# A change to a kernel

A Trainium2 kernel in raw Bass. Each change is traced through the code before it is run; then its result is given, and at the end why.

## The inputs

From the reference program:

~~~python
D_MODEL = 1024
BATCH = 1
SEQ = 256
DEPTH = 1
NSA_HEADS = 8
NSA_KV_HEADS = 2
NSA_HEAD_DIM = 64
CMP_BLOCK = 32
CMP_STRIDE = 16
CMP_HIDDEN = 256
SEL_BLOCK = 64
SEL_TOPK = 8
WINDOW = 512
Q_BLOCK = 64
FORCE_BONUS = 1e4
GLA_HEADS = 4
GLA_KEY_DIM = 64
GLA_VAL_DIM = 128
GLA_CHUNK = 64
GLA_GATE_RANK = 16
GLA_TAU = 16.0
ROPE_THETA = 500000.0
ROPE_DIM = NSA_HEAD_DIM // 4
N_EXPERTS = 32
TOP_K = 4
D_FF = 1024
SWIGLU_LIMIT = 7.0
SWIGLU_ALPHA = 1.702
EXPERT_BLOCK = 256
EPS = 1e-6
NEG_INF = -1e30
NSA_WIDTH = NSA_HEADS * NSA_HEAD_DIM
NSA_KV_WIDTH = NSA_KV_HEADS * NSA_HEAD_DIM
GLA_KEY_WIDTH = GLA_HEADS * GLA_KEY_DIM
GLA_WIDTH = GLA_HEADS * GLA_VAL_DIM
IN_SIZES = (NSA_WIDTH, NSA_KV_WIDTH, NSA_KV_WIDTH, NSA_KV_WIDTH, NSA_KV_WIDTH, NSA_KV_WIDTH, NSA_KV_WIDTH,
            NSA_HEADS * 3, GLA_KEY_WIDTH, GLA_KEY_WIDTH, GLA_WIDTH, GLA_GATE_RANK, GLA_WIDTH)
IN_WIDTH = sum(IN_SIZES)
kernel_name = 'hybrid_nsa_gla_moe_block'
~~~

The reference program's inputs, by name, type and shape:

~~~text
x: float32 [1, 256, 1024]
positions: int32 [1, 256]
norm1_g: float32 [1, 1024]
w_in: float32 [1, 1024, 2856]
nsa_q_norm_g: float32 [1, 64]
nsa_k_norm_g: float32 [1, 3, 64]
cmp_pos_k: float32 [1, 32, 64]
cmp_w1_k: float32 [1, 2048, 256]
cmp_w2_k: float32 [1, 256, 64]
cmp_pos_v: float32 [1, 32, 64]
cmp_w1_v: float32 [1, 2048, 256]
cmp_w2_v: float32 [1, 256, 64]
gla_w_gate: float32 [1, 16, 256]
gla_b_gate: float32 [1, 256]
gla_norm_g: float32 [1, 128]
w_out: float32 [1, 1024, 1024]
norm2_g: float32 [1, 1024]
w_router: float32 [1, 1024, 32]
b_router: float32 [1, 32]
w_gate_up: float32 [1, 32, 1024, 2048]
b_gate_up: float32 [1, 32, 2048]
w_down: float32 [1, 32, 1024, 1024]
b_down: float32 [1, 32, 1024]
~~~

## The kernel

This version passes the check below. Parts that the changes do not touch are left out, as marked.

~~~python
import math
import numpy as np
import concourse.bass as bass
from concourse import mybir
from contextlib import ExitStack
F32 = mybir.dt.float32
I32 = mybir.dt.int32
ALU = mybir.AluOpType
ACT = mybir.ActivationFunctionType
AX = mybir.AxisListType
P = 128
S, D = 256, 1024
NT = S // P
DK = D // P
DH = 64
HKV, G = 2, 4
HQ = HKV * G
NCMP, CST, CBL = 15, 16, 32
HID = 256
HKO = 32
NCW = HKO + NCMP
GH, DV, CH = 4, 128, 64
RANK = 16
GTAU = 16.0
E, TOPK, FF = 32, 4, 1024
# ... lines 26 to 32 left out
PROJ = [("w", 1024, 280), ("kv", 512, 512), ("q", 0, 512), ("gqk", 1304, 512), ("gv", 1816, 512), ("gr", 2344, 512)]
# ... lines 34 to 42 left out
GROUPS = [-(-(E * (r + 1) - FIRST - LAST) // NSTEP) for r in range(ROUNDS)]
# ... lines 44 to 47 left out
UP_PIECES = 2
UP_K, DN_K = DK // UP_PIECES, DK
ROWW = 2 * FF
PARTS = {5: ("part0", 3), 6: ("part1", 1), 7: ("stage6", 3), 8: ("part3", 1), 9: ("down0", 2), 10: ("part0", 6), 11: ("part1", 2),
         12: ("part2", 1)}
ALL_PARTS = (6, 2, 1, 1)
FQ = DN_K // 2
# ... lines 55 to 63 stand in the diff
PI32 = 3.1415925
RSQRT_SEED = 1597463007.0
def heads_of(u):
# ... lines 67 to 69 left out
def decoder_layer(nc, x, positions, norm1_g, w_in, nsa_q_norm_g, nsa_k_norm_g, cmp_pos_k, cmp_w1_k, cmp_w2_k,
                  cmp_pos_v, cmp_w1_v, cmp_w2_v, gla_w_gate, gla_b_gate, gla_norm_g, w_out, norm2_g,
                  w_router, b_router, w_gate_up, b_gate_up, w_down, b_down, out):
    ctx = ExitStack()
    with ctx:
        place = [(nc.sbuf_base + 31) // 32 * 32]
        def at(name, shape, dt, offset):
            return nc.alloc_sbuf_tensor_at(name, shape, dt, offset=offset)
        def sb(name, shape, dt=F32):
            words = int(np.prod(shape[1:]))
            t = at(name, shape, dt, place[0])
            place[0] += (words * 4 + 31) // 32 * 32
            return t
        stage_at = place[0]
        stage = [sb(f"stage{i}", [P, SLOTW]) for i in range(NSLOT)]
        ident = sb("ident", [P, P])
        ones = sb("ones", [P, P])
# ... lines 87 to 90 left out
        bias_t = sb("bias_t", [P, 2 * FF // P, E])
# ... lines 92 to 98 left out
        extra = sb("extra", [P, SLOTW])
        spare = [place[0] + 4 * SLOTW * i for i in range(NRING - NSLOT - 1)]
        stage += [at(f"stage{NSLOT + i}", [P, SLOTW], F32, o) for i, o in enumerate(spare)]
# ... lines 102 to 108 stand in the diff
        hidt = sb("hidt", [P, 2, CH + NCW])
        qrt = sb("qrt", [P, G, S])
        assert place[0] <= spare[1]
# ... lines 112 to 114 left out
        sta = sb("sta", [P, 2, 3, DV])
        assert place[0] <= spare[2]
        place[0] = spare[2]
        pb_at = place[0]
# ... lines 119 to 128 left out
        gv = sb("gv", [P, NT, 512])
        gr = sb("gr", [P, NT, 512])
        stage.append(at(f"stage{NRING - 1}", [P, SLOTW], F32, a_at))
# ... lines 132 to 134 left out
        pairs = [at(f"pair{q}", [P, 2 * SLOTW], F32, slot_at[a]) for q, (a, b) in enumerate(PAIRS)]
        wrt = sb("wrt", [P, DK, E])
        brt = sb("brt", [P, E])
# ... lines 138 to 151 left out
        pgw = sb("pgw", [P, NT, 2, CAP])
        pgt = sb("pgt", [P, S])
        assert place[0] <= nc.sbuf_usable_end
# ... lines 155 to 161 stand in the diff
        glag = sb("glag", [P, DV])
        wgate = sb("wgate", [RANK + 1, 256])
        glrt = sb("glrt", [RANK + 1, S])
        w2 = sb("w2", [P, 2, 2, DH])
        cmask = sb("cmask", [P, 256])
# ... lines 167 to 173 stand in the diff
        kcq = sb("kcq", [NCW, DH])
        vcs = sb("vcs", [NCW, DH])
        poss = sb("poss", [P, NT], I32)
# ... lines 177 to 179 left out
        posl = sb("posl", [16, 2, P])
        post = sb("post", [P, 2, 16])
        kct = sb("kct", [P, NCMP])
# ... lines 183 to 189 stand in the diff
        pcs = at("pcs", [P, NT, G, DH], F32, pb_at)
        sgr = at("sgr", [P, NT, 512], F32, shared)
        ot = at("ot", [P, DK, S], F32, a_at)
        gsq = at("gsq", [P, 2, 512], F32, shared + 4096)
        x1t = at("x1t", [P, DK, S], F32, b_at)
# ... lines 195 to 201 stand in the diff
        def stc(*shape):
            n = int(np.prod(shape))
            v = st[:, st_used[0]:st_used[0] + n]
# ... lines 205 to 210 left out
        ms_x, rs_x, nw_x, rq_x = stc(NT), stc(NT), stc(NT), stc(NT)
# ... lines 212 to 219 left out
        lg, lgm = stc(NT, E + TOPK), stc(NT, E + TOPK)
        top, msk, gate, lgr = stc(NT, 8), stc(NT, E), stc(NT, E), stc(NT, E)
        gsum, ntop = stc(NT), stc(NT)
        s = {n: ctx.enter_context(nc.semaphore("s_" + n)) for n in (
            "xin0 xin1 w_low grows1 grows g1_full g1t xt_full xt ms_x rsx proj_full proj small const act dve rope sin "
            "late rows_full gains glrw glrt_full glrt bias decay_full absz loga bexp dec qd qdt_full qdt at_full ats "
            "u_full sta sgr grg o_full gsq glaout kx_full kx post_full post tb h_full sigh hid ht_full hidt "
# ... lines 227 to 260 left out
        def bc(ap, n):
            return ap.unsqueeze(len(ap.shape)).to_broadcast(list(ap.shape) + [n])
# ... lines 263 to 280 left out
        def _(sp):
# ... lines 282 to 284 left out
            for i in range(NF):
                if i >= NSLOT:
                    front_used(sp, i - NSLOT)
                if i < NP:
                    name, c0, width = PROJ[i]
# ... lines 290 to 410 left out
        def _(pool):
            c = [0]
            def step(ins):
                c[0] += 1
                ins.then_inc(s["const"], 1)
                pool.wait_ge(s["const"], c[0])
            def select(t, compare_op, fill, base, pattern, mult):
                step(nc.gpsimd.affine_select(out=t, in_=t, compare_op=compare_op, fill=fill, base=base,
                                             pattern=pattern, channel_multiplier=mult))
            step(nc.gpsimd.memset(ident[:], 0.0))
            select(ident[:], ALU.not_equal, 1.0, 0, [[-1, P]], 1)
            pool.dma_start(grows2[:], norm2_g[0].rearrange("(j q) -> j q", j=UP_PIECES)).then_inc(s["grows"], 16)
            step(nc.gpsimd.memset(glrt[:], 1.0))
            step(nc.gpsimd.memset(ones[:], 1.0))
            small = [
# ... lines 426 to 439 stand in the diff
                (wrt[:].rearrange("p (j i) e -> p j (i e)", i=UP_K), w_router[0].rearrange("(j p i) e -> p j (i e)", p=P, i=UP_K)),
            ] + [(bdn[r * E:(r + 1) * E, :], b_down[0][:, 512 * (r % 2):512 * (r % 2) + 512]) for r in range(4)]
            assert len(small) == N_SMALL and len(late) == N_LATE
            pool.wait_ge(s["stage0"], 16)
            pool.wait_ge(s["ms_x"], 2)
            for dst, src in small:
                pool.dma_start(dst, src, allow_slow_non_contiguous=True).then_inc(s["small"], 16)
            for dst, src in late:
                pool.dma_start(dst, src, allow_slow_non_contiguous=True).then_inc(s["late"], 16)
# ... lines 449 to 457 stand in the diff
            step(nc.gpsimd.memset(cmask[:], 0.0))
            select(cmask[:], ALU.is_ge, NEG, P, [[-1, 2 * P]], 1)
            step(nc.gpsimd.memset(mc01[:], 1.0))
            select(mc01[:], ALU.is_ge, 0.0, 1 - CBL, [[P, NT], [-CST, NCMP]], 1)
            step(nc.gpsimd.memset(stri[:], 1.0))
            select(stri[:], ALU.is_gt, 0.0, 0, [[1, P]], -1)
            step(nc.gpsimd.iota(iota_i[:], [[1, CAP]], base=1, channel_multiplier=0))
            assert c[0] == N_CONST, c[0]
        @block.scalar
        def _(act):
# ... lines 468 to 472 left out
            def evac(n):
                name, ti = PROJ[n // NT][0], n % NT
                b = banks[PROJ_BANKS[n]]
                def scaled(dst, src):
                    return nc.scalar.activation(dst, src, ACT.Copy, scale=rs_x[:, ti:ti + 1])
# ... lines 478 to 489 left out
                else:
                    last = scaled({"gv": gv, "gr": gr}[name][:, ti, :], b[:, 0:512])
                last.then_inc(s["proj"], 1)
            def exps(u):
# ... lines 494 to 496 left out
                for h in range(HKV):
                    for n in range(heads_of(u) // HKV):
                        v = pb[:, u % 2, h, n * keys:(n + 1) * keys]
                        c = h * (heads_of(u) // HKV) + n
                        nc.scalar.activation(v, v, ACT.Exp, bias=smax[:, u, c:c + 1], scale=SCALE,
                                             accum_out=sden[:, u, c:c + 1]).then_inc(s["pexp"], 1)
            def evac_pt(u):
                if u:
                    act.wait_ge(s["pv_full"], u)
                for h in range(HKV):
                    act.wait_ge(s["pt_full"], HKV * u + h + 1)
                    nc.scalar.copy(pt[:, h, :], banks[2 + h][:]).then_inc(s["pts"], 1)
# ... lines 509 to 516 left out
            evac(0)
            evac(1)
            evac(2)
            act.wait_ge(s["const"], 3)
# ... lines 521 to 528 stand in the diff
            act.wait_ge(s["absz"], 1)
            link(nc.scalar.activation(en[:], en[:], ACT.Exp, scale=-1.0))
            nc.scalar.activation(en[:], en[:], ACT.Ln, bias=1.0).then_inc(s["absz"], 1)
            act.wait_ge(s["rope"], 1)
            nc.scalar.activation(rope[:, 2, :, :], rope[:, 0, :, :], ACT.Sin)
            nc.scalar.activation(rope[:, 3, :, :], rope[:, 0, :, :], ACT.Sin, scale=0.5).then_inc(s["sin"], 1)
# ... lines 535 to 537 left out
            for i in range(2):
                for h in range(HKV):
                    nc.scalar.copy(kx[i * DH:(i + 1) * DH, :, h, :], kvt[h * DH:(h + 1) * DH, :, :, i])\
                        .then_inc(s["kx"], 1)
            act.wait_ge(s["post_full"], 1)
            nc.scalar.copy(post[:], banks[0][:, 256:288].rearrange("p (c k) -> p c k", c=2)).then_inc(s["post"], 1)
            evac(5)
            act.wait_ge(s["decay_full"], 2)
# ... lines 546 to 554 stand in the diff
            nc.scalar.activation(gsig, gt[:, :, 0:24], ACT.Tanh, scale=0.5).then_inc(s["gsg"], 1)
            for ti in range(NT):
                act.wait_ge(s["qt_full"], ti + 1)
                nc.scalar.copy(qt[:, :, ti * P:(ti + 1) * P], banks[4 + ti][:].rearrange("p (g t) -> p g t", g=G))\
                    .then_inc(s["qt"], 1)
            act.wait_ge(s["h_full"], 2)
            for r in (0, CH):
                nc.scalar.activation(hid[r:r + NCW, :], banks[3][r:r + NCW, 0:HID], ACT.Tanh, scale=0.5)\
                    .then_inc(s["sigh"], 1)
            for ti in range(NT):
                act.wait_ge(s["qr_full"], ti + 1)
                nc.scalar.copy(qrt[:, :, ti * P:(ti + 1) * P], banks[1 + ti][:].rearrange("p (g t) -> p g t", g=G))\
                    .then_inc(s["qrt"], 1)
            act.wait_ge(s["qr_full"], 3)
            nc.scalar.copy(kst[:], banks[4][:].rearrange("p (b t) -> p b t", b=2)).then_inc(s["qrt"], 1)
            exps(0)
            act.wait_ge(s["ht_full"], 1)
            nc.scalar.copy(hidt[:], banks[5][:, 0:2 * (CH + NCW)].rearrange("p (k n) -> p k n", k=2)).then_inc(s["hidt"], 1)
# ... lines 573 to 577 left out
            nc.scalar.copy(kct[0:DH, :], banks[5][0:DH, 384:384 + NCMP])
            nc.scalar.copy(kct[DH:P, :], banks[5][0:DH, 384 + HKO:384 + NCW]).then_inc(s["kct"], 1)
            evac(8)
            for n, t in enumerate((qdt, kdt)):
                act.wait_ge(s["qdt_full"], n + 1)
                nc.scalar.copy(t[:], banks[2 + n][:].rearrange("p (h t) -> p h t", h=2)).then_inc(s["qdt"], 1)
# ... lines 584 to 594 left out
            nc.scalar.activation(sgr[:], gr[:], ACT.Tanh, scale=0.5).then_inc(s["sgr"], 1)
            act.wait_ge(s["csub"], 1)
            for h in range(HKV):
                v = pcs[:, :, :, h * HKO:h * HKO + NCMP]
                nc.scalar.activation(v, v, ACT.Exp, scale=SCALE).then_inc(s["cexp"], 1)
            evac_pt(5)
            act.wait_ge(s["pv_full"], 6)
            for ti in range(NT):
                act.wait_ge(s["pct_full"], ti + 1)
                nc.scalar.copy(pt[0:DH, ti, :], banks[2 + ti][0:DH, :]).then_inc(s["pct"], 1)
# ... lines 605 to 622 left out
            def root(ti):
                act.wait_ge(s["sd"], 2 * ti + 1)
                nc.scalar.activation(sd_y[:, ti:ti + 1], ms2[:, ti, 1:2], ACT.Sqrt, scale=1.0 / D,
                                     bias=half_y[:, ti:ti + 1]).then_inc(s["sd"], 1)
# ... lines 627 to 646 left out
            nc.scalar.activation(gate, lgr, ACT.Exp).then_inc(s["gexp"], 1)
            for half, b in enumerate((x_bank, banks[6])):
                act.wait_ge(s["xfill"], half + 1)
                nc.scalar.copy(xg[:, 256 * half:256 * (half + 1)], b[:, 0:256]).then_inc(s["xg_first"], 1)
            def glu_out(c, g=None):
                consumed(act, c, g)
                nc.scalar.copy(gu[:, 0, :].rearrange("p (i q) -> p q i", i=FQ),
                               up_banks[0][:].rearrange("p (q i) -> p q i", i=FQ)).then_inc(s["gu_hi"], 1)
            def down_out(c, g=None):
                consumed(act, c, g)
                nc.scalar.copy(ys[:], down_bank[:]).then_inc(s["ys"], 1)
            def rows_out(n):
                act.wait_ge(s["xfill"], n + 2)
                nc.scalar.copy(xg[:], x_bank[:]).then_inc(s["xrows"], 1)
            def slots_out(n):
                act.wait_ge(s["slots"], n + 1)
                nc.scalar.copy(pgt[:], x_bank[:, 0:S]).then_inc(s["pgt"], 1)
            def gate_of(n):
                act.wait_ge(s["clamp"], 2 * n + 1)
                nc.scalar.activation(sig[:], glu[:], ACT.Sigmoid, scale=ALPHA).then_inc(s["sigm"], 1)
            def step(n, it, g=None):
                glu_out(piece(n, 1), g)
                rows_out(it + 1)
                down_out(piece(n, 2), g)
                slots_out(it - 1)
                gate_of(it)
# ... lines 673 to 675 left out
            nc.scalar.copy(gtt[:], banks[6][:, 0:S]).then_inc(s["gtt"], 1)
# ... lines 677 to 694 left out
            for half in range(2):
                cols = slice(S * half, S * (half + 1))
                act.wait_ge(s["down_last"], half + 1)
                nc.scalar.copy(ys[:, cols], up_banks[half][:, 0:S]).then_inc(s["ys"], 1)
                for ti in range(NT):
                    act.wait_ge(s["comb"], last_step * NT + (half * NT + ti + 1))
                    nc.scalar.copy(yout[:, ti, cols], banks[2 * ti][:, cols]).then_inc(s["yout_act"], 1)
        @block.vector
        def _(dve):
# ... lines 704 to 724 left out
            def slots_of(n):
                if n == 1:
                    return iota_f[:].unsqueeze(1).to_broadcast([P, NT, CAP])
                return iota_f[:].unsqueeze(1).unsqueeze(1).to_broadcast([P, NT, 2, CAP])
            def one_hot(it):
                V.tensor_tensor(onehot[:], slots_of(1), place_of(posm, it, 1), ALU.is_equal).then_inc(s["oh"], 1)
                dve.wait_ge(s["oh"], it)
                V.tensor_tensor(onehot[:], onehot[:], bc(rs_y[:], CAP), ALU.mult).then_inc(s["onehot"], 1)
            def rows_in(n):
                dve.wait_ge(s["xturn"], n)
                V.tensor_tensor(xs[:].rearrange("p (b c) n -> p b c n", b=2),
                                x_bank[:].rearrange("p (c b n) -> p b c n", c=4, b=2),
                                bc(gt2[:, DK:2 * DK].rearrange("p (b c) -> p b c", b=2), CAP), ALU.mult)\
                    .then_inc(s["xs"], 1)
            def first_rows_in():
                for half, b in enumerate((x_bank, banks[6])):
                    c = slice(2 * half, 2 * (half + 1))
                    dve.wait_ge(s["xt_first"], half + 1)
                    V.tensor_tensor(xs[:].rearrange("p (b c) n -> p b c n", b=2)[:, :, c, :],
                                    b[:, 0:256].rearrange("p (c b n) -> p b c n", c=2, b=2),
                                    bc(gt2[:, DK:2 * DK].rearrange("p (b c) -> p b c", b=2)[:, :, c], CAP), ALU.mult)\
# ... lines 746 to 749 left out
            for q in range(4):
                dve.wait_ge(s["xt_full"], q + 1)
                ti, half = q // 2, q % 2
                V.tensor_tensor(xt[:, 4 * half:4 * half + 4, ti * P:(ti + 1) * P],
                                banks[q][:].rearrange("p (k t) -> p k t", k=4),
                                bc(gt2[:, 4 * half:4 * half + 4], P), ALU.mult).then_inc(s["xt"], 1)
            dve.wait_ge(s["ms_x"], NT)
            link(V.tensor_scalar(ms_x, ms_x, 1.0 / D, EPS, ALU.mult, ALU.add))
            rsqrt(ms_x, rs_x, nw_x).then_inc(s["rsx"], 1)
            dve.wait_ge(s["rsx"], 1)
            V.tensor_scalar(rq_x, rs_x, SCALE, None, ALU.mult)
            for i in range(RD // 2):
# ... lines 762 to 778 stand in the diff
                                 invf[:].unsqueeze(1).to_broadcast([P, NT, RD // 2]), ALU.mult))
            link(V.tensor_scalar(rope[:, 1, :, :], rope[:, 0, :, :], 1 / (2 * math.pi), MAGIC, ALU.mult, ALU.add))
            link(V.tensor_scalar(rope[:, 1, :, :], rope[:, 1, :, :], -MAGIC, None, ALU.add))
            for c in TWO_PI:
                link(V.scalar_tensor_tensor(out=rope[:, 0, :, :], in0=rope[:, 1, :, :], scalar=-c,
                                            in1=rope[:, 0, :, :], op0=ALU.mult, op1=ALU.add))
            V.tensor_scalar(rope[:, 0, :, :], rope[:, 0, :, :], PI32, -PI32, ALU.min, ALU.max).then_inc(s["rope"], 1)
            dve.wait_ge(s["const"], N_CONST)
# ... lines 787 to 790 left out
            V.tensor_tensor(wrt[:], wrt[:], bc(gt2[:, DK:2 * DK], E), ALU.mult)
# ... lines 792 to 794 left out
            link(V.tensor_scalar(loga[:], z, 0.0, None, ALU.min))
            dve.wait_ge(s["absz"], 2)
            V.tensor_tensor(loga[:], loga[:], en[:], ALU.subtract).then_inc(s["loga"], 1)
            dve.wait_ge(s["sin"], 1)
            link(V.tensor_tensor(rope[:, 3, :, :], rope[:, 3, :, :], rope[:, 3, :, :], ALU.mult))
            link(V.tensor_scalar(rope[:, 3, :, :], rope[:, 3, :, :], -2.0, 1.0, ALU.mult, ALU.add))
            def norm_heads(ti):
                dve.wait_ge(s["proj"], 5 + ti)
                link(V.tensor_tensor(sq[:], rr[:, ti], rr[:, ti], ALU.mult))
                link(V.tensor_reduce(ms_r[:, ti, :], sq[:], AX.X, ALU.add))
                link(V.tensor_scalar(ms_r[:, ti, :], ms_r[:, ti, :], 1.0 / DH, EPS, ALU.mult, ALU.add))
                link(rsqrt(ms_r[:, ti, :], rs_r[:, ti, :], nw_r[:, ti, :]))
                link(V.tensor_tensor(rr[:, ti], rr[:, ti], bc(rs_r[:, ti, :], DH), ALU.mult))
                V.tensor_tensor(rr[:, ti], rr[:, ti], g12[:], ALU.mult).then_inc(s["rn"], 1)
            def turn_heads(ti):
                sin = rope[:, 2, ti, :].unsqueeze(1).to_broadcast([P, 12, RD // 2])
                cos = rope[:, 3, ti, :].unsqueeze(1).to_broadcast([P, 12, RD // 2])
# ... lines 812 to 816 left out
                V.tensor_tensor(rtmp[:, 1], hi, sin, ALU.mult)
                V.tensor_tensor(rtmp[:, 2], hi, cos, ALU.mult)
                link(V.tensor_tensor(rtmp[:, 3], lo, sin, ALU.mult))
# ... lines 820 to 826 stand in the diff
            for c in range(2):
                V.memset(tb[:, c, :, NCMP:HKO], 0.0)
                for h in range(HKV):
                    steps_of = kx[:, c, h, :].rearrange("p (n k) -> p k n", k=8)
                    for half in range(2):
                        k8 = slice(8 * half, 8 * half + 8)
                        V.tensor_tensor(tb[:, c, k8, h * HKO:h * HKO + NCMP], steps_of[:, :, half:half + NCMP],
                                        bc(post[:, c, k8], NCMP), ALU.add).then_inc(s["tb"], 1)
# ... lines 835 to 837 left out
            for c, r in enumerate((0, CH)):
                dve.wait_ge(s["sigh"], c + 1)
                V.scalar_tensor_tensor(out=hid[r:r + NCW, :], in0=hid[r:r + NCW, :], scalar=1.0,
                                       in1=banks[3][r:r + NCW, 0:HID], op0=ALU.add, op1=ALU.mult).then_inc(s["hid"], 1)
            dve.wait_ge(s["gsg"], 1)
            link(V.tensor_scalar(gsig, gsig, 0.5, 0.5, ALU.mult, ALU.add))
            gates = gsig.rearrange("p t (h b) -> p t h b", b=3)
            n_soft = [0]
            def soft(u):
# ... lines 847 to 853 left out
                for h in range(HKV):
                    V.tensor_tensor(pb[:, u % 2, h, :].rearrange("p (g k) -> p g k", g=per),
                                    banks[h][:].rearrange("p (g k) -> p g k", g=per),
                                    mask.unsqueeze(1).to_broadcast([P, per, keys]), ALU.add).then_inc(s["soft"], 1)
# ... lines 858 to 861 left out
            def weigh(u):
# ... lines 863 to 870 left out
                v = pb[:, u % 2].rearrange("p h (g k) -> p (h g) k", g=per)
                V.tensor_tensor(v, v, bc(co, 512 // per), ALU.mult).then_inc(s["scaled"], 1)
            def gla_rows(ti):
# ... lines 874 to 880 stand in the diff
            soft(0)
            gla_rows(0)
            soft(1)
# ... lines 884 to 886 left out
            link(V.tensor_copy(kcn[:], banks[5][0:NCW, 256:256 + DH]))
            V.tensor_copy(vcs[:], banks[5][0:NCW, 256 + DH:256 + 2 * DH]).then_inc(s["kcn"], 1)
            link(V.tensor_tensor(kcq[:], kcn[:], kcn[:], ALU.mult))
            link(V.reduce_sum(ms_k[0:NCW, :], kcq[:], AX.X))
            link(V.tensor_scalar(ms_k[0:NCW, :], ms_k[0:NCW, :], 1.0 / DH, EPS, ALU.mult, ALU.add))
            link(rsqrt(ms_k[0:NCW, :], rs_k[0:NCW, :], nw_k[0:NCW, :]))
            V.scalar_tensor_tensor(out=kcn[:], in0=kcn[:], scalar=rs_k[0:NCW, :], in1=gk0[:],
# ... lines 894 to 900 left out
            for par in range(2):
                dve.wait_ge(s["at_full"], 1)
                V.tensor_tensor(ats[:, par].rearrange("p t h n -> p (t h) n"),
                                banks[2 + par][:].rearrange("p (a n) -> p a n", a=4),
                                tri[:].unsqueeze(1).to_broadcast([P, 4, P]), ALU.mult).then_inc(s["ats"], 1)
            weigh(4)
            soft(5)
            dve.wait_ge(s["u_full"], 1)
# ... lines 909 to 923 stand in the diff
            dve.wait_ge(s["cs_full"], 1)
            for h in range(HKV):
                v = pcs[:, :, :, h * HKO:h * HKO + NCMP]
                for ti in range(NT):
                    last = V.tensor_tensor(v[:, ti], banks[h][:, ti * 64:ti * 64 + G * NCMP]
                                           .rearrange("p (g n) -> p g n", g=G),
                                           mcneg[:, ti, :].unsqueeze(1).to_broadcast([P, G, NCMP]), ALU.add)
            link(last)
            for h in range(HKV):
# ... lines 933 to 935 left out
                last = V.tensor_tensor(v, v, bc(cm, NCMP), ALU.subtract)
            last.then_inc(s["csub"], 1)
            for h in range(HKV):
# ... lines 939 to 941 left out
                for ti in range(NT):
                    last = V.tensor_tensor(v[:, ti], v[:, ti],
                                           mc01[:, ti, :].unsqueeze(1).to_broadcast([P, G, NCMP]), ALU.mult)
                link(last)
                link(V.tensor_reduce(cd, v, AX.X, ALU.add))
# ... lines 947 to 949 left out
            for h in range(HKV):
                v = pcs[:, :, :, h * HKO:h * HKO + NCMP]
                last = V.tensor_tensor(v, v, bc(cden.rearrange("p t (h g) -> p t h g", h=HKV)[:, :, h, :], NCMP), ALU.mult)
            last.then_inc(s["pc"], 1)
            dve.wait_ge(s["sgr"], 1)
            link(V.scalar_tensor_tensor(out=gr[:], in0=sgr[:], scalar=1.0, in1=gr[:], op0=ALU.add, op1=ALU.mult))
            gr4 = gr[:].rearrange("p t (h d) -> p (t h) d", h=GH)
            V.tensor_tensor(gr4, gr4, glag[:].unsqueeze(1).to_broadcast([P, NT * GH, DV]), ALU.mult).then_inc(s["grg"], 1)
# ... lines 958 to 977 left out
            def residual(q):
# ... lines 979 to 981 left out
                V.tensor_tensor(xr[:, ti, cols], banks[2 * ti + m][:], xr[:, ti, cols], ALU.add).then_inc(s["x1"], 1)
            def half_square(ti):
                dve.wait_ge(s["sqy"], 2 * ti + 1)
                V.tensor_scalar(half_y[:, ti:ti + 1], ms2[:, ti, 0:1], 1.0 / D, EPS, ALU.mult, ALU.add).then_inc(s["sd"], 1)
# ... lines 986 to 994 left out
            def choose(ti):
# ... lines 996 to 1002 left out
                V.tensor_tensor(msk[:, ti, :], lgm[:, ti, 0:E], lg[:, ti, 0:E], ALU.not_equal).then_inc(s["msk"], 1)
# ... lines 1004 to 1015 left out
            V.tensor_tensor(lgr, lg[:, :, 0:E], bc(ntop, E), ALU.add).then_inc(s["ntop"], 1)
# ... lines 1017 to 1033 left out
            V.tensor_scalar(rounds_i[:], rounds_f[:, 0:1], float(GROUPS[0]), None, ALU.add).then_inc(s["rounds"], 1)
# ... lines 1035 to 1040 left out
            V.tensor_tensor(gate, gate, bc(gsum, E), ALU.mult).then_inc(s["gate"], 1)
# ... lines 1042 to 1046 left out
            def lin_out(c, g=None):
                consumed(dve, c, g)
                V.tensor_copy(gu[:, 1, :].rearrange("p (i q) -> p q i", i=FQ),
                              up_banks[1][:].rearrange("p (q i) -> p q i", i=FQ)).then_inc(s["gu_lo"], 1)
            def swiglu_in(n):
                bias = bias_t[:].rearrange("p (a b c) e -> p a c b e", a=2, b=2)[:, :, :, :, bass.ds(n % E, 1)]
                for a, dst, told in ((0, glu, "glu_in"), (1, lin, "lin_in")):
                    dve.wait_ge(s["up_t"], n * 2 + (a + 1))
                    V.tensor_tensor(dst[:], up_banks[a][:].rearrange("p (c b n) -> p c b n", c=4, b=2),
                                    bias[:, a].to_broadcast([P, 4, 2, CAP]), ALU.add).then_inc(s[told], 1)
# ... lines 1057 to 1071 left out
            def step(n, it, g=None):
                lin_out(piece(n, 1), g)
                dve.wait_ge(s["xfill"], it + 3)
                one_hot(it + 2)
                rows_in(it + 1)
                dve.wait_ge(s["slots"], it)
                slot_gates(it)
                swiglu_in(it)
                swiglu(it)
# ... lines 1081 to 1111 left out
        def _(pe):
            mm, tp = nc.tensor.matmul, nc.tensor.transpose
            pe.wait_ge(s["const"], 2)
            for n in range(10):
                tp(banks[7][:, 0:P], ident[:], ident[:])
            for ti in range(NT):
# ... lines 1118 to 1123 left out
                if ti == 0:
                    pe.wait_ge(s["grows1"], 16)
                    tp(banks[4][:, 0:DK], grows[:], ident[0:DK, 0:DK]).then_inc(s["g1_full"], 1)
            def project(n, part=None):
                name, c0, width = PROJ[n // NT]
                piece, ti = n // NT, n % NT
                if part != 1:
# ... lines 1131 to 1135 left out
                    elif n in (8, 9):
                        pe.wait_ge(s["qd"], n - 7)
# ... lines 1138 to 1176 left out
            def values(u):
                br, ti, half = UNITS[u]
                first = u == 0 or (ti == 1 and UNITS[u - 1][1] == 0)
                for h in range(HKV):
                    pe.wait_ge(s["pts"], HKV * u + h + 1)
                    for k in range(ti + 1):
                        v = kv[:, k, 256 + 128 * br + h * DH:256 + 128 * br + (h + 1) * DH]
                        for a in range(2):
# ... lines 1185 to 1190 left out
                            last = mm(dst, v, src, start=first and h == 0 and k == 0, stop=True, skip_group_check=True)
# ... lines 1192 to 1194 left out
            for half in range(2):
# ... lines 1196 to 1199 left out
                for ti in range(NT):
                    pe.wait_ge(s["xt"], 2 * ti + half + 1)
                    for k in range(4 * half, 4 * half + 4):
                        last = mm(banks[PROJ_BANKS[ti]][:, 0:280 + RANK], xt[:, k, ti * P:(ti + 1) * P],
# ... lines 1204 to 1208 left out
            pe.wait_ge(s["proj"], 2)
            pe.wait_ge(s["xt"], 4)
            for ti in range(NT):
# ... lines 1212 to 1229 stand in the diff
            last.then_inc(s["decay_full"], 1)
            project(4)
            pe.wait_ge(s["proj"], 4)
            pe.wait_ge(s["gains"], 1)
            for c in range(2):
                for ti in range(NT):
                    last = tp(banks[3][:, (2 * c + ti) * P:(2 * c + ti + 1) * P], kv[:, ti, c * P:(c + 1) * P], ident[:])
            last.then_inc(s["kx_full"], 1)
            for c in range(2):
                last = tp(banks[0][:, 256 + 16 * c:256 + 16 * c + 16], posl[:, c, :], ident[0:16, 0:16])
            last.then_inc(s["post_full"], 1)
# ... lines 1241 to 1251 stand in the diff
                              blk2[:], start=True, stop=True)
            last.then_inc(s["decay_full"], 1)
            pe.wait_ge(s["rn"], 1)
# ... lines 1255 to 1266 left out
            pe.wait_ge(s["bexp"], 1)
# ... lines 1268 to 1271 left out
            for br in range(2):
                for ti in range(NT):
                    last = tp(banks[4][:, (2 * br + ti) * P:(2 * br + ti + 1) * P],
                              rr[:, ti, HQ + 2 * br:HQ + 2 * br + 2, :], ident[:])
# ... lines 1276 to 1304 left out
            tp(banks[5][0:DH, 384:384 + NCW], kcn[:], ident[0:NCW, 0:NCW]).then_inc(s["kct_full"], 1)
# ... lines 1306 to 1308 left out
            pe.wait_ge(s["qd"], 2)
            for n, src in enumerate((qd, kd)):
                for hp in range(2):
                    for ti in range(NT):
                        last = tp(banks[2 + n][:, hp * S + ti * P:hp * S + (ti + 1) * P], src[:, ti, hp * P:(hp + 1) * P],
                                  ident[:])
# ... lines 1315 to 1322 left out
            for ti in range(NT):
                for hp in range(2):
                    for par in range(2):
                        last = mm(banks[2 + par][:, (2 * ti + hp) * P:(2 * ti + hp + 1) * P],
                                  kdt[par * 64:par * 64 + 64, hp, ti * P:(ti + 1) * P],
                                  qdt[par * 64:par * 64 + 64, hp, ti * P:(ti + 1) * P], start=True, stop=True)
# ... lines 1329 to 1336 left out
            for first in ((0, 1), (2,)):
                for hp in range(2):
                    for ci in first:
                        ti, r = ci // 2, 64 * (ci % 2)
                        for par in range(2):
# ... lines 1342 to 1352 stand in the diff
                for g in range(G):
                    for h in range(HKV):
                        last = mm(banks[h][:, ti * 64 + g * NCMP:ti * 64 + (g + 1) * NCMP],
# ... lines 1356 to 1361 left out
            for ti in range(NT):
                for hp in range(2):
                    for par in range(2):
                        h = 2 * hp + par
                        c0 = (2 * ti + hp) * DV
                        mm(banks[6 + par][:, c0:c0 + DV], ats[:, par, ti, hp, :], gv[:, ti, h * DV:(h + 1) * DV],
                           start=ti == 0 and hp == 0, stop=True, skip_group_check=True)
            def state_part(hp):
                for ti in range(NT):
                    c0 = (2 * ti + hp) * DV
                    for j in range(2):
                        ci = 2 * ti + j
                        if ci:
                            for par in range(2):
                                last = mm(banks[6 + par][64 * j:64 * j + 64, c0:c0 + DV],
                                          qdt[par * 64:par * 64 + 64, hp, ti * P + 64 * j:ti * P + 64 * j + 64],
                                          sta[par * 64:par * 64 + 64, hp, ci - 1, :], start=False, stop=True,
                                          skip_group_check=True)
                return last
            values(5)
            pe.wait_ge(s["pc"], 1)
            for ti in range(NT):
# ... lines 1384 to 1389 stand in the diff
            def compressed_values(a, ti, swap):
                h = ti ^ swap
                return mm(banks[4 + ti][a * DH:(a + 1) * DH, h * 256:(h + 1) * 256],
# ... lines 1393 to 1405 left out
            def project_out(q, first, end):
# ... lines 1407 to 1409 left out
                for k in range(first, end):
                    last = mm(banks[2 * ti + m][:], ot[:, k, ti * P:(ti + 1) * P], front_slot(i)[:, k, :],
# ... lines 1412 to 1473 left out
            mm(banks[6][:, E:2 * E], ones[:], msk[:, 0, :], start=False, stop=True).then_inc(s["pos_full"], 1)
# ... lines 1475 to 1636 left out
            def step(n, it, g):
                up(n, it, g)
                gather(it + 1)
                down(n, it, g)
                between(it)
# ... lines 1642 to 1725 left out
~~~

## The check

Each version is built for the chip and then run in the instruction-level simulator with its race detector on. The run must end, and the outputs must be finite and agree with the reference within bounds. A version can fail by a data race, a semaphore race, a deadlock, NaN or inf, wrong values, a read of memory that it has not written, or a refusal by the build. The simulator fills memory that was never written with NaN and refuses most reads of bytes that still belong to an earlier tile.

## Change 1, to the kernel above

~~~diff
--- before.py
+++ after.py
@@ -55,9 +55,9 @@
 PROJ_BANKS = [4, 5, 6, 7, 4, 5, 6, 7, 6, 7, 6, 7]
 UNITS = [(0, 0, 0), (1, 0, 0), (0, 1, 0), (0, 1, 1), (1, 1, 0), (1, 1, 1)]
 QUARTERS = [(0, 0), (1, 0), (0, 1), (1, 1)]
-N_SMALL = 10
+N_SMALL = 13
 N_LATE = 7
-N_CONST = 20
+N_CONST = 17
 FILLER = -3e38
 MAGIC = 12582912.0
 TWO_PI = (6.28125, 0.0019340515136718750, 2 * math.pi - 6.28125 - 0.0019340515136718750)
@@ -102,7 +102,6 @@
         spare_end = place[0] + 4 * SLOTW * len(spare)
         eb = sb("eb", [P, NT, 256])
         en = sb("en", [P, NT, 256])
-        es = sb("es", [P, NT, 256])
         loga = sb("loga", [P, NT, 256])
         kst = sb("kst", [P, 2, S])
         hid = sb("hid", [P, HID])
@@ -155,7 +154,7 @@
         place[0] = shared
         rr = sb("rr", [P, NT, 12, DH])
         g12 = sb("g12", [P, 12, DH])
-        vecs = sb("vecs", [1, 4 * DH + DV + E])
+        vecs = sb("vecs", [P, 4 * DH + DV + E])
         gt = sb("gt", [P, NT, 24 + RANK])
         grows = sb("grows", [DK, P])
         grows2 = sb("grows2", [UP_PIECES, UP_K * P])
@@ -167,7 +166,6 @@
         mc01 = sb("mc01", [P, NT, NCMP])
         mcneg = sb("mcneg", [P, NT, NCMP])
         tri = sb("tri", [P, P])
-        after = sb("after", [P, P])
         blk2 = sb("blk2", [P, 2])
         gk0 = sb("gk0", [NCW, DH])
         kcn = sb("kcn", [NCW, DH])
@@ -183,7 +181,7 @@
         dect = sb("dect", [P, 2, 4])
         assert place[0] <= nc.sbuf_usable_end, (place[0], nc.sbuf_usable_end)
         junk = at("junk", [P, D], F32, pb_at)
-        brow = at("brow", [E, 2 * FF], F32, pb_at)
+        brow = at("brow", [P, 2, 256], F32, pb_at)
         sq = at("sq", [P, 12, DH], F32, pb_at)
         tb = at("tb", [P, 2, 16, NCW], F32, a_at)
         kx = at("kx", [P, 2, HKV, P], F32, a_at + 6016)
@@ -195,7 +193,7 @@
         sqx = gsq
         go = at("go", [P, NT, 512], F32, b_at)
         yout = at("yout", [P, NT, D], F32, yout_at)
-        qd, kd, kstate = eb, en, es
+        qd, kd = eb, en
         banks = [ctx.enter_context(nc.psum_tensor(f"bank{i}", [P, 512], F32)) for i in range(8)]
         up_banks, down_bank, x_bank = banks[4:6], banks[6], banks[7]
         st_used = [0]
@@ -426,14 +424,15 @@
                 (wgate[0:RANK, :], gla_w_gate[0]),
                 (wgate[RANK:RANK + 1, :], gla_b_gate[0:1, :]),
                 (poss[:], positions[0].rearrange("(t p) -> p t", p=P)),
-                (vecs[:, 0:DH], nsa_q_norm_g[0:1, :]),
-                (vecs[:, DH:4 * DH], nsa_k_norm_g.rearrange("o b d -> o (b d)")),
-                (vecs[:, 4 * DH:4 * DH + DV], gla_norm_g[0:1, :]),
-                (vecs[:, 4 * DH + DV:], b_router[0:1, :]),
-                (brow[:], b_gate_up[0]),
+                (vecs[:, 0:DH], nsa_q_norm_g[0:1, :].to_broadcast([P, DH])),
+                (vecs[:, DH:4 * DH], nsa_k_norm_g.rearrange("o b d -> o (b d)").to_broadcast([P, 3 * DH])),
+                (vecs[:, 4 * DH:4 * DH + DV], gla_norm_g[0:1, :].to_broadcast([P, DV])),
+                (vecs[:, 4 * DH + DV:], b_router[0:1, :].to_broadcast([P, E])),
                 (posl[:, 0, :], cmp_pos_k[0].rearrange("(c i) d -> c (i d)", i=2)),
                 (posl[:, 1, :], cmp_pos_v[0].rearrange("(c i) d -> c (i d)", i=2)),
             ]
+            small += [(brow[E * q:E * (q + 1), :, :], b_gate_up[0].rearrange("e (a c) -> e a c", a=2)[:, :, 256 * q:256 * (q + 1)])
+                      for q in range(4)]
             late = [
                 (w2[:, 0, :, :], split_k(cmp_w2_k[0])),
                 (w2[:, 1, :, :], split_k(cmp_w2_v[0])),
@@ -449,9 +448,6 @@
             step(nc.gpsimd.memset(tri[:], 1.0))
             select(tri[:], ALU.is_ge, 0.0, 0, [[1, P]], -1)
             step(nc.gpsimd.memset(tri[0:CH, CH:P], 0.0))
-            step(nc.gpsimd.memset(after[:], 1.0))
-            select(after[:], ALU.is_ge, 0.0, -1, [[-1, P]], 1)
-            step(nc.gpsimd.memset(after[CH:P, 0:CH], 0.0))
             step(nc.gpsimd.memset(blk2[:], 0.0))
             step(nc.gpsimd.memset(blk2[0:CH, 0:1], 1.0))
             step(nc.gpsimd.memset(blk2[CH:P, 1:2], 1.0))
@@ -521,8 +517,6 @@
             act.wait_ge(s["glrt_full"], 1)
             nc.scalar.copy(glrt[0:RANK, :], banks[0][0:RANK, 0:S]).then_inc(s["glrt"], 1)
             evac(3)
-            act.wait_ge(s["rows_full"], 2)
-            nc.scalar.copy(bias_t[:], banks[1][:].rearrange("p (k e) -> p k e", e=E)).then_inc(s["bias"], 1)
             act.wait_ge(s["decay_full"], 1)
             z = banks[2][:].rearrange("p (t n) -> p t n", t=NT)
             nc.scalar.activation(en[:], z, ACT.Abs).then_inc(s["absz"], 1)
@@ -546,9 +540,7 @@
             act.wait_ge(s["loga"], 1)
             b = banks[2][:].rearrange("p (t n) -> p t n", t=NT)
             nc.scalar.activation(eb[:], b, ACT.Exp, scale=1.0 / GTAU)
-            nc.scalar.activation(en[:], b, ACT.Exp, scale=-1.0 / GTAU)
-            nc.scalar.activation(es[:], banks[1][:].rearrange("p (t n) -> p t n", t=NT), ACT.Exp, scale=1.0 / GTAU)\
-                .then_inc(s["bexp"], 1)
+            nc.scalar.activation(en[:], b, ACT.Exp, scale=-1.0 / GTAU).then_inc(s["bexp"], 1)
             nc.scalar.activation(dect[:], banks[0][:, 300:308].rearrange("p (h c) -> p h c", h=2), ACT.Exp,
                                  scale=1.0 / GTAU).then_inc(s["dec"], 1)
             act.wait_ge(s["proj"], 2)
@@ -762,17 +754,20 @@
                 last = V.memset(invf[:, i:i + 1], float(np.exp(np.float32(-math.log(THETA)) * np.float32(2 * i) / np.float32(RD))))
             link(last)
             dve.wait_ge(s["rows_full"], 1)
-            heads = banks[3][:, 0:4 * DH].rearrange("p (b d) -> p b d", d=DH)
+            dve.wait_ge(s["small"], 16 * N_SMALL)
+            heads = vecs[:, 0:4 * DH].rearrange("p (b d) -> p b d", d=DH)
             V.tensor_copy(g12[:, 0:HQ, :], heads[:, 0:1, :].to_broadcast([P, HQ, DH]))
             for b in range(2):
                 V.tensor_copy(g12[:, HQ + 2 * b:HQ + 2 * b + 2, :], heads[:, 2 + b:3 + b, :].to_broadcast([P, 2, DH]))
-            V.tensor_copy(gk0[:], banks[3][0:NCW, DH:2 * DH])
+            V.tensor_copy(gk0[:], vecs[0:NCW, DH:2 * DH])
             V.tensor_copy(gt2[:, DK:2 * DK].rearrange("p (j i) -> p j i", i=UP_K),
                           banks[3][:, 448:448 + DK].rearrange("p (i j) -> p j i", i=UP_K))
-            V.tensor_copy(brt[:], banks[3][:, 4 * DH + DV:4 * DH + DV + E])
-            V.tensor_scalar(glag[:], banks[3][:, 4 * DH:4 * DH + DV], 0.5, None, ALU.mult).then_inc(s["gains"], 1)
+            V.tensor_copy(brt[:], vecs[:, 4 * DH + DV:4 * DH + DV + E])
+            V.tensor_scalar(glag[:], vecs[:, 4 * DH:4 * DH + DV], 0.5, None, ALU.mult).then_inc(s["gains"], 1)
             dve.wait_ge(s["gains"], 1)
             dve.wait_ge(s["small"], 16 * N_SMALL)
+            V.transpose(bias_t[:].rearrange("p (a k) e -> p a k e", a=2),
+                        brow[:].rearrange("p a (c k) -> p a k c", k=DN_K)).then_inc(s["bias"], 1)
             posf = rope[:, 4, 0, 0:NT]
             link(V.tensor_copy(posf, poss[:]))
             link(V.tensor_tensor(rope[:, 0, :, :], bc(posf, RD // 2),
@@ -820,7 +815,7 @@
                 dve.wait_ge(s["qt_full"], ti + 1)
                 V.tensor_tensor(lo, rtmp[:, 0], rtmp[:, 1], ALU.subtract).then_inc(s["qr_ready"], 1)
                 V.tensor_tensor(hi, rtmp[:, 2], rtmp[:, 3], ALU.add).then_inc(s["qr_ready"], 1)
-            dve.wait_ge(s["rows_full"], 2)
+            dve.wait_ge(s["bias"], 1)
             norm_heads(0)
             dve.wait_ge(s["kx"], 4)
             dve.wait_ge(s["post"], 1)
@@ -874,7 +869,7 @@
                 dve.wait_ge(s["bexp"], 1)
                 dve.wait_ge(s["proj_full"], 7 + ti)
                 b = banks[PROJ_BANKS[6 + ti]]
-                for t, c0, sc in ((qd, 0, rq_x), (kd, 256, rs_x), (kstate, 256, rs_x)):
+                for t, c0, sc in ((qd, 0, rq_x), (kd, 256, rs_x)):
                     last = V.scalar_tensor_tensor(out=t[:, ti, :], in0=b[:, c0:c0 + 256], scalar=sc[:, ti:ti + 1],
                                                   in1=t[:, ti, :], op0=ALU.mult, op1=ALU.mult)
                 last.then_inc(s["qd"], 1)
@@ -909,15 +904,12 @@
             dve.wait_ge(s["dec"], 1)
             for ci in range(3):
                 u = banks[2 + ci % 2][:, (ci // 2) * 256:(ci // 2) * 256 + 256].rearrange("p (h d) -> p h d", h=2)
-                if ci == 0:
-                    last = V.tensor_copy(sta[:, :, 0, :], u)
-                else:
-                    for hp in range(2):
-                        last = V.scalar_tensor_tensor(out=sta[:, hp, ci, :], in0=sta[:, hp, ci - 1, :],
-                                                      scalar=dect[:, hp, ci:ci + 1], in1=u[:, hp, :],
-                                                      op0=ALU.mult, op1=ALU.add)
-                last.then_inc(s["sta"], 1)
-                dve.wait_ge(s["sta"], ci + 1)
+                if ci:
+                    V.tensor_tensor(sta[:, :, ci, :], sta[:, :, ci - 1, :], u, ALU.add).then_inc(s["sta"], 1)
+                    dve.wait_ge(s["sta"], 2 * ci)
+                    u = sta[:, :, ci, :]
+                V.tensor_tensor(sta[:, :, ci, :], u, bc(dect[:, :, ci], DV), ALU.mult).then_inc(s["sta"], 1)
+                dve.wait_ge(s["sta"], 2 * ci + 1)
             weigh(5)
             dve.wait_ge(s["pt_full"], HKV * 5)
             link(V.memset(pcs[:], 0.0))
@@ -1212,18 +1204,12 @@
                 last = tp(banks[0][0:RANK, ti * P:(ti + 1) * P], gt[:, ti, 24:24 + RANK], ident[:])
             last.then_inc(s["glrt_full"], 1)
             project(3)
-            pe.wait_ge(s["small"], 16 * N_SMALL)
-            pe.wait_ge(s["const"], 4)
-            mm(banks[3][:, 0:4 * DH + DV + E], ones[0:1, :], vecs[:], start=True, stop=True)
             pe.wait_ge(s["grows"], 16)
             for i in range(UP_K):
                 last = tp(banks[3][:, 448 + UP_PIECES * i:448 + UP_PIECES * (i + 1)],
                           grows2.rearrange("j (q i) -> j i q", i=UP_K)[:, i, :], ident[0:UP_PIECES, 0:UP_PIECES])
             last.then_inc(s["rows_full"], 1)
-            for k in range(2 * FF // P):
-                rows = brow[:].rearrange("e (a q b i) -> e a b i q", a=2, b=2, i=FQ)[:, k // 8, k // FQ % 2, k % FQ, :]
-                last = tp(banks[1][:, k * E:(k + 1) * E], rows, ident[0:E, 0:E])
-            last.then_inc(s["rows_full"], 1)
+            pe.wait_ge(s["small"], 16 * N_SMALL)
             pe.wait_ge(s["glrt"], 1)
             for ti in range(NT):
                 last = mm(banks[2][:, ti * 256:(ti + 1) * 256], glrt[:, ti * P:(ti + 1) * P], wgate[:], start=True, stop=True)
@@ -1241,11 +1227,9 @@
             project(5)
             pe.wait_ge(s["loga"], 1)
             pe.wait_ge(s["const"], N_CONST)
-            pe.wait_ge(s["bias"], 1)
             pe.wait_ge(s["post"], 1)
             for ti in range(NT):
                 mm(banks[2][:, ti * 256:(ti + 1) * 256], tri[:], loga[:, ti, :], start=True, stop=True)
-                mm(banks[1][:, ti * 256:(ti + 1) * 256], after[:], loga[:, ti, :], start=True, stop=True)
             for ti in range(NT):
                 for hp in range(2):
                     last = mm(banks[0][:, 300 + hp * 4 + ti * 2:300 + hp * 4 + ti * 2 + 2], loga[:, ti, hp * P:(hp + 1) * P],
@@ -1342,11 +1326,11 @@
                             h = 2 * hp + par
                             c0 = (ci // 2) * 256 + hp * DV
                             last = mm(banks[2 + ci % 2][par * 64:par * 64 + 64, c0:c0 + DV],
-                                      kstate[r:r + 64, ti, h * 64:(h + 1) * 64], gv[r:r + 64, ti, h * DV:(h + 1) * DV],
+                                      kd[r:r + 64, ti, h * 64:(h + 1) * 64], gv[r:r + 64, ti, h * DV:(h + 1) * DV],
                                       start=True, stop=True)
             last.then_inc(s["u_full"], 1)
             project(11, 1)
-            pe.wait_ge(s["sta"], 3)
+            pe.wait_ge(s["sta"], 4)
             turned(4)
             pe.wait_ge(s["soft"], HKV * 6)
             for ti in range(NT):
@@ -1384,6 +1368,7 @@
                 for g in range(G):
                     last = tp(banks[2 + ti][0:DH, g * P:(g + 1) * P], pcs[:, ti, g, :], ident[:])
                 last.then_inc(s["pct_full"], 1)
+            pe.wait_ge(s["sta"], 5)
             state_part(0)
             state_part(1).then_inc(s["o_full"], 1)
             pe.wait_ge(s["pct"], 2)
~~~

### Trace

1. Hunks in order.
 - Constants: `N_SMALL` 10 to 13, `N_CONST` 20 to 17.
 - `es` dropped from the spare-slot area.
 - `vecs` becomes `[P, 416]`; `after` dropped.
 - `brow` becomes `[P, 2, 256]` at `pb_at`; `kstate` dropped, with `qd, kd = eb, en`.
 - The small DMAs: four broadcast `vecs` loads and four `brow` loads.
 - Pool: the three `after` steps removed.
 - ACT: the `bias_t` copy from bank 1 removed; `bexp` moves to the `en` activation.
 - DVE: gains read from `vecs`; `V.transpose` into `bias_t` increments `bias`; a wait on `bias` replaces `rows_full` 2.
 - `gla_rows` loses `kstate`; the `sta` recurrence is rewritten.
 - PE: the ones-row matmul, 16 transposes into bank 1 and the `after` matmuls removed; the `u` matmul reads `kd`; `sta` waits become 4 and 5.

2. Do the counts match? The old list holds two `wgate`, `poss`, four `vecs`, `brow` and two `posl`: 10. The new one holds 9 without `brow`, plus 4, so 13, and waits use `16 * N_SMALL` = 208. Pool steps: `ident` 2, `glrt` 1, `ones` 1, `tri` 3, `blk2` 3, `cmask` 2, `mc01` 2, `stri` 2, iota 1, in all 17. `assert c[0] == N_CONST` holds.

3. Layout. `sb` sizes by `shape[1:]`, so `vecs` keeps 1664 bytes per partition. Removing `es` frees 2048 bytes and `after` 512; nothing grows. `assert place[0] <= spare[1]` loosens. `en` and `es` both lie in the same spare slot, before that assert, so a guard that let `es` be read by the `u` matmul covers `en` as well. The guard lines on SP are left out. `brow` shrinks from 8192 to 2048 bytes at `pb_at`.

4. Are the new DMAs shaped correctly? `[1, 64]` to `[128, 64]`, `[1, 192]` to `[128, 192]`, `[1, 128]` and `[1, 32]` likewise. The Trainium skill's DMA page says a source may repeat; the destinations name each element once. `b_gate_up[0]` is `[32, 2048]`; split at a=2 and cut to 256 columns it is `[32, 2, 256]`, matching `brow[32q:32q+32]`. The destination keeps partitions in dim 0.

5. Does `brow` on 128 partitions collide with `junk` or `sq`? The DMAs start after `pool.wait_ge(s["ms_x"], 2)`, as the earlier load over `junk` did on fewer partitions. The incrementing lines of `ms_x` are left out, yet that counter reaching 2 is also what DVE treats as both sums finished. `sq` is written in `norm_heads(0)`, after `dve.wait_ge(s["bias"], 1)`, hence after the transpose has read `brow`.

6. Is the transpose the same mapping? Input block (quadrant q, a, k) is 32 partitions e by 32 values c, at column `c*8+k`. The VectorE page describes independent 32×32 blocks, which fits. So `bias_t[32q+c, a*8+k, e]` = `b_gate_up[e, 1024a + 256q + 8c + k]`. With p = 32q+c the column is `1024a + 8p + k`. The old rows used `(a q b i)` with b=2, i=4: column `1024a + 8q' + 4b + i`, and k%8 = 4b+i. Identical. Both operands are SBUF fp32, shape `[128, 2, 8, 32]`, three free dims. The skill does not say whether a strided 4-byte block is allowed; that stays a small risk.

7. Who orders `vecs` and `bias_t`? DVE waits `small` ≥ 208 before `heads` is read and again before the transpose. All gains come from the same columns as the matmul row: 0:256, 256:384, 384:416. `bias_t` is read in `swiglu_in`, on DVE, after the `bias` wait. Bank 3's last gains read is the `gt2` copy, earlier on DVE than the `glag` operation that increments `gains`, which PE awaits before reusing bank 3.

8. Which waits went with the removed blocks? `rows_full` now reaches 1; the two printed waits for 2 are both gone. PE's `const` 4 guarded `ones`; the printed later use at bank 6 stands after `pe.wait_ge(s["const"], N_CONST)`. Does PE still read the ones row of `glrt` in order? ACT waits `const` 3, the `glrt` memset, then copies and increments `glrt`, which PE awaits; the chain is complete. `wgate` is covered by PE's retained `small` wait. The `bias` wait on PE guarded bank 1, no longer used there. ACT's missing `rows_full` wait blocks nothing.

9. `bexp` on the `en` activation: `eb` precedes it in the strict FIFO of ACT, and both bank 2 reads come no later. `en` is overwritten only after `loga` ≥ 1, when DVE has read it. DVE then waits `bexp` before forming `qd` and `kd`. PE waits `qd` ≥ 2 before reading either, ahead of the `u` matmuls.

10. Is the recurrence the same function? Formerly U used `exp(B - b_j)`, since `after` summed strictly later rows of the chunk, and S = dec·S' + U. Now U uses `exp(-b_j)` from `kd`, and S = dec·(S' + U), with dec = `exp(B)`. Equal algebraically. The factor `exp(-b_j)` was already in `kd` for in-chunk scores, so no new range appears. `dect` holds eight columns, `hp*4 + ti*2 + j`; column ci=0, newly read, is written by the same activation, and DVE waits `dec` ≥ 1. `bc(dect[:, :, ci], DV)` is `[128, 2, 128]`, matching `u`. Each instruction has at most one PSUM input.

11. `sta` counts. ci=0: multiply gives 1, wait 1. ci=1: add gives 2, wait 2; multiply gives 3, wait 3. ci=2: add gives 4, wait 4; multiply gives 5, wait 5. Every same-engine read-after-write is thus waited for, as the VectorE page requires. Bank reads are ci=0's multiply and the two adds, so `sta` ≥ 4 frees banks 2 and 3 for PE. Is the state itself final then? Not for ci=2, whose multiply is the fifth; `pe.wait_ge(s["sta"], 5)` stands before `state_part(0)`, the reader of `sta[..., ci - 1, :]`, up to index 2. Neither DVE wait depends on PE work after those points beyond `u_full`, already issued, so no cycle arises.

12. Nothing found leads to a failure. The riskiest new access is the strided `V.transpose` of `brow` into `bias_t`; its data are closed by `dve.wait_ge(s["small"], 16 * N_SMALL)` and its index map by step 6. The in-place state update is closed by the 4 and 5 waits. What remains is builder acceptance of the transpose and unseen waiters in left-out lines. The forecast is a pass.

Verdict before the run: it passes the check (chance of passing: 89 in 100).

### Result

The version passed the check.

## Why change 1 passed

A near version read memory that it had not written, or went out of bounds:

~~~text
RuntimeError: Attempt to read data for sbuf tensor wgate_120 (id: 77) accessed memory that's uninitialized
~~~

From that version to this one:

~~~diff
--- before.py
+++ after.py
@@ -1210,4 +1210,5 @@
                           grows2.rearrange("j (q i) -> j i q", i=UP_K)[:, i, :], ident[0:UP_PIECES, 0:UP_PIECES])
             last.then_inc(s["rows_full"], 1)
+            pe.wait_ge(s["small"], 16 * N_SMALL)
             pe.wait_ge(s["glrt"], 1)
             for ti in range(NT):
~~~

The place that could break most easily is the block of PE code that the change deletes. The old lines began with `pe.wait_ge(s["small"], 16 * N_SMALL)`, placed there for the matmul that read `vecs`. That wait also guarded `mm(..., glrt[:, ti * P:(ti + 1) * P], wgate[:], ...)` further down, because `wgate` is filled by the first two DMAs of `small`. The change removes the matmul but puts the wait back directly ahead of `pe.wait_ge(s["glrt"], 1)`.

The near version differs by that one line only, and its message names `wgate_120` as uninitialized. The reader is likely the `wgate[:]` matmul, since the message names no instruction. The `glrt` wait does not replace the missing one: its printed chain runs through `glrt_full` and `const`, neither of which the DMAs on `small` increment.

The threshold is exact. Thirteen DMAs add 16 each, so 208 is reached only when all have finished. The deciding rule is in the code (who writes `wgate` and which semaphore tells of it), with the Trainium skill's DMA page: the data have landed only at the full increment. A chip run of the near version is not run; it could multiply stale bytes.

The trace in hindsight. The forecast was right. Step 8 decided it: "`wgate` is covered by PE's retained `small` wait", which is exactly the line the near version lacks; step 2 supplied the 13 DMAs and the threshold of 208. Step 12 named the strided `V.transpose` as the riskiest access, while the neighbouring run broke at `wgate`. The result settles the doubt of steps 6 and 12 whether build and simulator accept that transpose. Steps 3 and 5 rested partly on left-out lines: the guards on the spare slots and the increments of `ms_x`.

To carry over. When a matmul and the semaphore wait ahead of it are removed, list every later operand on that engine filled by the DMAs the wait counted, such as `wgate` here, and check that a wait on the full count still precedes its first read.
